# Start-up of the batched x·yᵀ kernel: first input load, xb clearing and a ScalarE warm-up rearranged around the two critical sections

A Trainium2 kernel in Tile, reviewed for correctness before it was run.

## The reference

~~~python
import numpy as np
def setup_inputs():
    batch, n_heads, seq_t, seq_s, channels = 8, 12, 512, 512, 64
    return {
        "x": np.random.randn(batch, n_heads, seq_t, channels).astype(np.float32),
        "y": np.random.randn(batch, n_heads, seq_s, channels).astype(np.float32),
    }
def reference(x: np.ndarray, y: np.ndarray) -> np.ndarray:
    return np.einsum('bhtc,bhsc->bhts', x, y).astype(np.float32)
import numpy as _np_drawn
_drawn = setup_inputs
def setup_inputs():
    _np_drawn.random.seed(105514959)
    return _drawn()
~~~

## The kernel before

This version passed the check below.

~~~python
from contextlib import ExitStack
import concourse.bass as bass
import concourse.tile as tile
from concourse import bass_utils, mybir
from concourse._compat import with_exitstack
@with_exitstack
def kernel_body(
    ctx: ExitStack,
    tc: tile.TileContext,
    x: bass.AP,
    y: bass.AP,
    out: bass.AP,
):
    nc = tc.nc
    B, H, T, C = x.shape
    _, _, S, _ = y.shape
    P = 128
    G = 16
    Q = P // G
    R = T // Q
    NG = B * H // G
    NH = 2 * NG
    V = G // 4
    K = 8
    E = R // K
    D = 32
    SLOTS = 5
    SPLIT = 36
    W = S // 2
    fp32 = mybir.dt.float32
    bf16 = mybir.dt.bfloat16
    u32 = mybir.dt.uint32
    COPY = mybir.ActivationFunctionType.Copy
    assert C == 2 * D and S == T and R == 2 * D and Q * V == D
    xv = x.rearrange("b h t c -> (b h t c)").rearrange("(g p n) -> g p n", p=P, n=R * C)
    yv = y.rearrange("b h t c -> (b h t c)").rearrange("(g p n) -> g p n", p=P, n=R * C)
    ov = out.rearrange("b h t s -> (b h t s)").rearrange(
        "(o u h q n) -> o h q u n", u=2, h=V, q=Q * E, n=K * S
    )
    sb = ctx.enter_context(tc.tile_pool(name="sb", bufs=1))
    ps = ctx.enter_context(tc.tile_pool(name="ps", bufs=1, space=bass.MemoryType.PSUM))
    slots = [sb.tile([P, K * S], fp32, name=f"slot{i}") for i in range(SLOTS)]
    xks = [sb.tile([P, R, C], bf16, name=f"xk{i}") for i in range(NG - 1)]
    ybs = [[sb.tile([P, R // 2 * D], u32, name=f"yb{h}{i}") for i in range(NG - 1 + h)] for h in range(2)]
    xbs = [sb.tile([P, K * E * D], u32, name=f"xb{half}") for half in range(2)]
    xTs = [sb.tile([P, K * D * E], u32, name=f"xT{i}") for i in range(2)]
    yTs = [sb.tile([P, D * R // 2], u32, name=f"yT{i}") for i in range(2)]
    pms = [ps.tile([P, 4, S], fp32, name=f"pm{i}") for i in range(2)]
    engines = {"act": nc.scalar, "dve": nc.vector, "pool": nc.gpsimd, "pe": nc.tensor, "sp": nc.sync}
    sems, ticks, known, snaps, writer, readers = {}, {}, {e: {} for e in engines}, {}, {}, {}
    def need(name, points):
        best = {}
        for p, v in points:
            if known[name].get(p, 0) < v:
                best[p] = max(best.get(p, 0), v)
        for p, v in list(best.items()):
            if any(snaps[q, w].get(p, 0) >= v for q, w in best.items() if q != p):
                del best[p]
        for p, v in best.items():
            engines[name].wait_ge(sems[p], v)
            known[name][p] = v
            for q, w in snaps[p, v].items():
                known[name][q] = max(known[name].get(q, 0), w)
    def emit(name, make, reads=(), writes=(), dma=None):
        points = [writer[r] for r in (*reads, *writes) if r in writer]
        points += [v for w in writes for v in readers.get(w, ())]
        if name == "pool" and name in ticks:
            points.append((name, ticks[name]))
        need(name, points)
        p, step = (name, 1) if dma is None else (f"dma{dma}", 16)
        if p not in sems:
            sems[p] = tc.alloc_semaphore(p)
        make().then_inc(sems[p], step)
        at = (p, ticks.get(p, 0) + step)
        ticks[p] = at[1]
        snaps[at] = {**known[name], p: at[1]}
        if dma is None:
            snaps[at][name] = at[1]
        for r in reads:
            readers.setdefault(r, []).append(at)
        for w in writes:
            writer[w], readers[w] = at, []
    made_slots, loaded, later, late = [], {}, [], (V * NH - V - 1, V * NH - 1)
    in_front = ["dve", "pool", "dve", "act"]
    def copy(name, dst, src, reads, writes):
        emit(
            name,
            lambda: nc.scalar.activation(dst, src, COPY)
            if name == "act"
            else engines[name].tensor_copy(dst, src),
            reads,
            writes,
        )
    def both(i):
        return [("slot", i, 0), ("slot", i, 1)]
    def slot():
        made_slots.append(len(made_slots) % SLOTS)
        return made_slots[-1]
    def load(n):
        i = loaded[n] = slot()
        emit(
            "sp",
            lambda: nc.sync.dma_start(slots[i], (yv if n % 2 else xv)[n // 2]),
            writes=both(i),
            dma=i,
        )
    def compress(n):
        i = loaded.pop(n)
        g = n // 2
        if n % 2 == 0:
            xk = g % (NG - 1)
            dst = xks[xk].rearrange("p r c -> p (r c)")
            copy("act", dst, slots[i], both(i), [("xk", xk)])
            return
        ys = slots[i].rearrange("p (r c) -> p r c", c=C)
        for half in range(2):
            b = g % (NG - 1 + half)
            yv2 = ybs[half][b].bitcast(bf16).rearrange("p (j c w) -> p j w c", j=R // 2, w=2)
            for ch in range(2):
                copy(
                    in_front[2 * half + ch],
                    yv2[ch * 64:(ch + 1) * 64],
                    ys[half * 64:(half + 1) * 64, :, ch * D:(ch + 1) * D].rearrange(
                        "p (j w) c -> p j w c", w=2
                    ),
                    both(i),
                    [("yb", half, b, ch)],
                )
    def mix(i, name, part):
        g, half = divmod(i, 2)
        ch, u = divmod(part, 2)
        lo = half * 64 + u * D
        xk = g % (NG - 1)
        xv2 = xbs[half].bitcast(bf16).rearrange("p (k e c u) -> p k e c u", k=K, e=E, u=2)
        copy(
            name,
            xv2[part * D:(part + 1) * D, :, :, :, u],
            xks[xk][lo:lo + D, :, ch * D:(ch + 1) * D].rearrange("p (e k) c -> p k e c", k=K),
            [("xk", xk)],
            [("xb", half, part)],
        )
    def transposes(i):
        g, half = divmod(i, 2)
        b = g % (NG - 1 + half)
        emit(
            "dve",
            lambda: nc.vector.transpose(
                xTs[half].rearrange("p (k r e) -> p k e r", k=K, e=E),
                xbs[half].rearrange("p (k e c) -> p k e c", k=K, e=E),
            ),
            [("xb", half, part) for part in range(4)],
            [("xT", half)],
        )
        emit(
            "dve",
            lambda: nc.vector.transpose(
                yTs[half].rearrange("p (r j) -> p j r", r=D),
                ybs[half][b].rearrange("p (j c) -> p j c", c=D),
            ),
            [("yb", half, b, ch) for ch in range(2)],
            [("yT", half)],
        )
    def products(o, k):
        i, h = divmod(o, V)
        xT = xTs[i % 2].bitcast(bf16).rearrange("p (k h m) -> p k h m", k=K, h=V)
        yT = yTs[i % 2].bitcast(bf16)
        n = lambda j: min(S, size(o) - (k + j) * S)
        for j in range(4):
            last = nc.tensor.matmul(
                pms[k // 4][:, j, :n(j)], xT[:, k + j, h, :], yT[:, h * S:h * S + n(j)],
                start=True, stop=True,
            )
        return last
    def corner(o):
        i, h = divmod(o, V)
        xT = xTs[i % 2].bitcast(bf16).rearrange("p (k h m) -> p k h m", k=K, h=V)
        yT = yTs[i % 2].bitcast(bf16)
        kept = xks[1].bitcast(fp32).rearrange("p r c -> p (r c)")[:G, :]
        def make():
            for j in range(P // G):
                last = nc.tensor.matmul(
                    pms[0][:G, j // 2, j % 2 * W:(j % 2 + 1) * W],
                    xT[:, K - 1, h, j * G:(j + 1) * G],
                    yT[:, (h + 1) * S - W:(h + 1) * S],
                    start=True, stop=True,
                )
            return last
        emit("pe", make, [("xT", i % 2), ("yT", i % 2)], [("pm", 0)])
        copy("act", kept, pms[0].rearrange("p j s -> p (j s)")[:G, :], [("pm", 0)], [("xk", 1)])
        dst = ov[i, h].rearrange("(j a m) u n -> u m a j n", j=P // G, a=4)
        for r in range(4):
            emit(
                "sp",
                lambda: nc.sync.dma_start(
                    dst[r % 2, r // 2][:, :, K * S - W:],
                    kept[r::4].rearrange("p (j w) -> p j w", w=W),
                ),
                reads=[("xk", 1)],
                dma="corner",
            )
    def by_act(o):
        return o % 3 == 2 or o >= V * NH - V
    def size(o):
        return K * S - W if o == SPLIT else K * S
    def store(o, s):
        i, h = divmod(o, V)
        name = "act" if by_act(o) else "sp"
        emit(
            name,
            lambda: engines[name].dma_start(ov[i, h][:, :, :size(o)], slots[s][:, :size(o)]),
            reads=both(s),
            dma=s,
        )
    def result(o, s):
        for k in range(0, K, 4):
            pm = k // 4
            half = o // V % 2
            emit("pe", lambda: products(o, k), [("xT", half), ("yT", half)], [("pm", pm)])
            end = min(4 * S, size(o) - k * S)
            copy(
                "dve" if o in late else "act",
                slots[s][:, k * S:k * S + end],
                pms[pm].rearrange("p j s -> p (j s)")[:, :end],
                [("pm", pm)],
                [("slot", s, pm)],
            )
            if k == 0:
                while later:
                    store(*later.pop())
        if by_act(o):
            later.append((o, s))
        else:
            store(o, s)
        if o == SPLIT:
            corner(o)
    def prepare(i):
        if i < NH:
            transposes(i)
        if i + 1 < NH:
            for part in range(4):
                mix(i + 1, "dve", part)
    with tc.tile_critical():
        for g in range(SLOTS):
            load(g)
    with tc.tile_critical():
        for half, name in enumerate(("dve", "pool")):
            emit(
                name,
                lambda: engines[name].memset(xbs[half], 0.0),
                writes=[("xb", half, part) for part in range(4)],
            )
        front = []
        for n in range(2 * NG):
            if n == 11:
                result(3, slot())
            compress(n)
            mix(n // 4, "pool", n % 4)
            if n == 4:
                transposes(0)
            if n < 5:
                load(n + SLOTS)
            elif n in (6, 8):
                load(n // 2 + 7)
            elif n < 10:
                front.append(slot())
            if n > 7 and n < 11:
                result(n - 8, front[n - 8])
            if n == 9:
                transposes(1)
        prepare(2)
        for o in range(V, V * NH):
            result(o, slot())
            if o % V == V - 1:
                prepare(o // V + 2)
        store(*later.pop())
        need("pool", [("dmacorner", ticks["dmacorner"])])
        for i, name in enumerate(("dve", "pool", "dve", "pe", "act")):
            need(name, [(f"dma{i}", ticks[f"dma{i}"])])
_INS = ['x', 'y']
_OUTS = [((8, 12, 512, 512), 'float32')]
def kernel(**inputs):
    import numpy as _np
    import concourse.bacc as _bacc
    import concourse.tile as _tile
    from concourse import mybir as _mybir
    from concourse.bass_utils import run_bass_kernel_spmd as _run
    nc = _bacc.Bacc("TRN2", target_bir_lowering=False, num_devices=1)
    arrays, args = {}, []
    for name in _INS:
        a = _np.ascontiguousarray(inputs[name])
        if a.dtype.kind in "iu":
            a = a.astype(_np.int64)
        arrays[f"in_{name}_dram"] = a
        args.append(nc.dram_tensor(f"in_{name}_dram", a.shape, _mybir.dt.from_np(a.dtype), kind="ExternalInput").ap())
    for i, (shape, dtype) in enumerate(_OUTS):
        dt = _mybir.dt.from_np(_np.dtype(dtype))
        args.append(nc.dram_tensor(f"out_{i}_dram", shape, dt, kind="ExternalOutput").ap())
    with _tile.TileContext(nc) as tc:
        kernel_body(tc, *args)
    r = _run(nc, [arrays], core_ids=[0])
    got = tuple(r.results[0][f"out_{i}_dram"] for i in range(len(_OUTS)))
    return got[0]
~~~

## The change

The change shortens the start of the kernel. The first x load is issued as an ordinary Tile instruction ahead of the critical sections, so its transfer begins as early as possible. The two `xbs` memsets and a one-column ScalarE copy on a small `warm` tile run in the first section beside the remaining loads. The clearing work and ScalarE's first-use table load are thus hidden under the input DMAs, and the second section starts straight on compression.

~~~diff
--- before.py
+++ after.py
@@ -44,8 +44,9 @@
     ybs = [[sb.tile([P, R // 2 * D], u32, name=f"yb{h}{i}") for i in range(NG - 1 + h)] for h in range(2)]
     xbs = [sb.tile([P, K * E * D], u32, name=f"xb{half}") for half in range(2)]
     xTs = [sb.tile([P, K * D * E], u32, name=f"xT{i}") for i in range(2)]
     yTs = [sb.tile([P, D * R // 2], u32, name=f"yT{i}") for i in range(2)]
+    warm = sb.tile([P, 2], fp32, name="warm")
     pms = [ps.tile([P, 4, S], fp32, name=f"pm{i}") for i in range(2)]
     engines = {"act": nc.scalar, "dve": nc.vector, "pool": nc.gpsimd, "pe": nc.tensor, "sp": nc.sync}
     sems, ticks, known, snaps, writer, readers = {}, {}, {e: {} for e in engines}, {}, {}, {}
     def need(name, points):
@@ -238,18 +239,21 @@
             transposes(i)
         if i + 1 < NH:
             for part in range(4):
                 mix(i + 1, "dve", part)
+    loaded[0] = slot()
+    nc.sync.dma_start(slots[0], xv[0])
     with tc.tile_critical():
-        for g in range(SLOTS):
+        for g in range(1, SLOTS):
             load(g)
-    with tc.tile_critical():
         for half, name in enumerate(("dve", "pool")):
             emit(
                 name,
                 lambda: engines[name].memset(xbs[half], 0.0),
                 writes=[("xb", half, part) for part in range(4)],
             )
+        copy("act", warm[:, 1:], warm[:, :1], [], [])
+    with tc.tile_critical():
         front = []
         for n in range(2 * NG):
             if n == 11:
                 result(3, slot())
~~~

## The check

The check is the build for the chip, then a run in the instruction-level simulator with its race detector on. The run must end, and the outputs must be finite and agree with the reference within bounds. The ways it can end:

A. it passes
B. a data race: two accesses to the same memory (SBUF, PSUM or DRAM) that nothing orders, a PSUM bank conflict among them
C. a semaphore race: a wait that different increments can meet, or an increment or clear that is not ordered with a wait and can change what the wait sees
D. deadlock or hang: instructions wait on each other for ever, whether the build finds the cycle, the simulator stops, or the run times out
E. NaN or inf turns up in an output or on the way
F. wrong values: finite, but they differ from the reference by more than the check allows
G. a read of memory that was never written or still holds another tile's data, or an access out of bounds
H. the build refuses the kernel: no space, an operand or instruction that the hardware rules do not allow, or a check of the builder such as low-precision accumulation
I. the chip stops the program with an error

## The review, before the run

**Load of slot 0.** `nc.sync.dma_start(slots[0], xv[0])` no longer passes through `emit`, so `writer` has no entry for `("slot", 0, *)`. The reader, `compress(0)` on ScalarE, therefore issues no `dma0` wait. The order must come from Tile. The DMA is a tracked write of `slots[0]`, and the second `tile_critical` reads that tile, so the whole section has to wait for the DMA.

The first section touches only slots 1 to 4, `xbs` and `warm`, so its own accesses do not need that DMA. The order for slot 0 depends on section entry holding ScalarE, which a section treated as one unit should do. Later users of slot 0 are ordered behind ScalarE's copy: `load(5)` takes slot 5 % 5 = 0 and waits for that reader.

**Counts.** `dma0` now starts with `load(5)`, whose completion is 16, and `ticks` starts from the same point. Later waits and the closing `need(name, [(f"dma{i}", ...)])` stay consistent. `dma1` to `dma4` still count 16 for their first loads. `act` gains one tick from the warm copy, and `ticks["act"]` records it. Semaphores already spanned both sections in the version that passed.

**Slot order.** `loaded[0] = slot()` takes 0, and `range(1, SLOTS)` takes 1 to 4. `loaded.pop(n)` finds the same slots as before.

**xb clearing.** VectorE clears `xbs[0]` and GpSimd clears `xbs[1]`. Both go through `emit`, so `mix` still finds them in `writer`. GpSimd's self-wait on `ticks["pool"]` carries over into the second section.

**Space.** Per partition: slots 80 KiB, `xks` 40, `ybs` 44, `xbs` 16, `xTs` 16, `yTs` 8. That is 204 KiB. `warm` adds 8 bytes before padding. The Trainium skill's SBUF page gives about 208 KiB usable, so it fits.

**PSUM, layouts and products.** `pms`, the matmuls, the transposes, the corner and the stores are untouched.

**The warm tile.** This is the place that deserves the least trust: `copy("act", warm[:, 1:], warm[:, :1], [], [])`. It is the only instruction that names `warm`. It reads column 0 and writes column 1. No memset, DMA or copy anywhere writes column 0.

The empty `reads` and `writes` lists remove manual waits, but the operand is still fetched on all 128 partitions. The simulator holds NaN in bytes never written, so ScalarE's source holds 128 NaNs.

Nothing reads column 1, so the NaN cannot reach `out`, and on silicon the value would not matter. The question is whether the check objects to the access itself. No line initialises the source, so this suspicion cannot be closed. A memset of `warm` in the same section, ordered before the copy, would close it. So would a source that is already written.

If neither Tile nor the simulator objects to the unwritten operand, the rest appears sound and the run would pass. If the complaint is worded as a non-finite value on the way, the cause is the same line.

**Deadlock.** Section 1's new instructions have no waits: first writes to `xbs`, and an empty list for `warm`. Section 2 waits only on section 1 and the slot-0 DMA. No cycle was found.

**Numerics.** The bf16 path is unchanged.

Chances: A 0.28, B 0.06, C 0.02, D 0.02, E 0.19, F 0.01, G 0.38, H 0.03, I 0.01.

Forecast: G

## The result

The version read memory that it had not written, or went out of bounds.

~~~text
RuntimeError: Attempt to read data for sbuf tensor warm_88 (id: 33) accessed memory that's uninitialized
~~~

## Why

**The fault.** The change adds a two-column tile, `warm = sb.tile([P, 2], fp32, name="warm")`, and one instruction that uses it:

`copy("act", warm[:, 1:], warm[:, :1], [], [])`

In `copy`, the `"act"` case becomes `nc.scalar.activation(dst, src, COPY)`. The destination is column 1 and the source is column 0, on all 128 partitions. No memset, DMA, copy or other instruction writes column 0. The first instruction that touches `warm` therefore reads bytes that nobody has filled.

**How the message follows.** The tool names the tensor: "Attempt to read data for sbuf tensor warm_88 (id: 33) accessed memory that's uninitialized". Only one instruction names `warm`, and its only read is `warm[:, :1]`, so the message has one possible source.

The same instruction does write part of the tile. That write covers column 1 only, so it initialises none of the bytes read. Having a place in SBUF does not give the tile any contents.

The empty lists `[], []` do not exempt the operand. They only tell the kernel's own bookkeeping in `emit` that there is nothing to wait for and nothing to record. ScalarE still fetches the source.

**Lines with nothing to do with it.** Three parts of the change never touch `warm`:
- the early `nc.sync.dma_start(slots[0], xv[0])`;
- the loop `for g in range(1, SLOTS):`;
- the move of the `xbs` memsets into the first section.

Declaring `warm` reads nothing by itself.

**Repair.** No repair is shown. A small one that keeps the warm-up initialises the source and makes ScalarE wait for it (not run):

~~~python
emit("dve", lambda: nc.vector.memset(warm, 0.0), writes=["warm"])
copy("act", warm[:, 1:], warm[:, :1], ["warm"], ["warm"])
~~~

The memset should stand before the `xbs` loop, so that ScalarE does not wait behind VectorE's large clear. The key `"warm"` matters. With empty lists, `emit` would place no wait between VectorE's write and ScalarE's read, and within the critical section the order rests on those waits.

This removes the cause: the bytes are defined and ordered before they are read. Deleting the warm-up copy and its tile would also remove the read, at the price of the warm-up (not run).

**Not settled.** The error shows nothing about the rest of the change. The load of slot 0 bypasses `emit`, so `compress(0)` has no `dma0` wait. Its order depends on Tile holding the second critical section, ScalarE included, until that DMA is complete. Whether that holds under the race detector is not run, and neither is agreement of the outputs. The message also does not say at which stage it was raised.

## On a chip

On the evidence shown, only the checker objects to this read: column 0 would hold whatever was left in SBUF, and the copy would put it into `warm[:, 1:]`, which no line reads, so it cannot reach `out`. This rests on the code; nothing shown says that the chip stops on a read of unwritten SBUF, and no chip run is shown.

## The review in hindsight

The review was right in both place and letter. The deciding step was to search for a producer of the source operand: "It reads column 0 and writes column 1. No memset, DMA or copy anywhere writes column 0." It then separated two things that are easy to merge: "The empty `reads` and `writes` lists remove manual waits, but the operand is still fetched on all 128 partitions."

It also saw that the result goes nowhere, and did not take that as an excuse. A dead result settles whether this copy can make `out` wrong, not whether the read is allowed. The remaining choice was between a refused read (G), no complaint and so a pass (A), and a NaN complaint (E), and it ranked G first, as the message bears out.

Its argument for the slot-0 load, that Tile holds ScalarE at entry to the second section, is plausible, but the failing run neither confirms nor refutes it.

## What to carry to other kernels

When a change adds a warm-up or dummy instruction, find what writes every byte of its source and what orders that write before the read, even if nothing uses the result. A write by the same instruction to another column of the tile does not initialise the column it reads. In a kernel that keeps its own dependency lists, empty lists remove waits and not the operand access, so the initialising write and the read that follows it both need entries there, unless something else orders them.
